# A change to a kernel

A Trainium2 kernel in raw Bass. Each change is traced through the code before it is run; then its result is given, and at the end why.

## The inputs

From the reference program:

~~~python
D_MODEL = 1024
BATCH = 1
SEQ = 256
DEPTH = 1
RET_HEADS = 4
RET_QK_DIM = 128
RET_V_DIM = 256
RET_CHUNK = 128
RET_QK_W = RET_HEADS * RET_QK_DIM
RET_V_W = RET_HEADS * RET_V_DIM
NA_HEADS = 8
NA_HEAD_DIM = 64
NA_W = NA_HEADS * NA_HEAD_DIM
GRID_W = 64
NA_WIN_ROWS = 8
NA_WIN_COLS = 16
NA_Q_BLOCK_COLS = 16
NA_K_BLOCK_COLS = 32
NA_REL_ROWS = 2 * NA_WIN_ROWS - 1
NA_REL_COLS = 2 * NA_WIN_COLS - 1
D_FF = 2816
RMS_EPS = 1e-6
ROPE_BASE = 10000.0
NEG_INF = -1e30
MIX_SPLITS = (RET_QK_W, RET_QK_W, RET_V_W, RET_V_W, NA_W, NA_W, NA_W, D_MODEL, D_MODEL)
MIX_IN_W = sum(MIX_SPLITS)
DEPTH_2 = 2
N_MIXERS = 2
N_A = (DEPTH_2 + 1) // 2
N_B = DEPTH_2 // 2
WIDTH = 3 * D_MODEL // 2
LRU_HEADS = 12
LRU_BLOCK = WIDTH // LRU_HEADS
CONV_A = 4
CONV_B = 3
LRU_C = 8.0
NORM_EPS = 1e-6
_drawn_inputs = setup_inputs
def setup_inputs(seed=0):
    out = dict(first_inputs(seed))
    for name, value in second_inputs(seed + 1).items():
        if name != "x":
            out[name + "_2"] = value
    return out
def setup_inputs(seed=0):
    import zlib
    import numpy as np
    out = dict(_drawn_inputs(seed))
    spreads = {}
    factors = {'na_rel_bias': 8.0,
     'ffn2_post_norm': 3.031,
     'norm_g_2': 3.491,
     'a_conv_b_2': 3.123,
     'a_gate_b_2': 8.0,
     'final_g_2': 2.836}
    for name, (base, spread) in spreads.items():
        noise = np.random.default_rng([zlib.crc32(name.encode()), seed]).standard_normal(out[name].shape)
        drawn = base * np.exp(spread * noise) if base else spread * noise
        out[name] = __import__('jax').numpy.asarray(drawn.astype(out[name].dtype))
    for name, factor in factors.items():
        out[name] = (out[name] * factor).astype(out[name].dtype)
    return out
~~~

## The kernel

This version passes the check below. Parts that the changes do not touch are left out, as marked.

~~~python
from contextlib import ExitStack
import numpy as np
import concourse.bass as bass
from concourse import mybir
F32 = mybir.dt.float32
F32R = mybir.dt.float32r
ALU = mybir.AluOpType
ACT = mybir.ActivationFunctionType
P = 128
S = 256
T = S // P
DM = 1024
KD = DM // P
# ... lines 14 to 16 left out
RH, RQ, RV = 4, 128, 256
NH, ND = 8, 64
GW, GR = 64, S // 64
WIN = 16
QB, KB = 16, 32
NB = GW // QB
KEY0 = [min(max(b * QB - WIN // 2, 0), GW - KB) for b in range(NB)]
KINDS = [0, 1, 1, 2]
UNITS = NH // 2 * NB
REL_R, REL_C = 15, 31
EPS = 1e-6
BIG = 1e30
UNIT = 512
GROUP = 4 * UNIT
RING = 6
STAGES = [("f1_in", 22), ("f1_out", 11), ("mix_in", 26), ("na_out", 2), ("ret_out", 4), ("mix_out", 4),
          ("f2_in", 22), ("f2_out", 11), ("a_in", 12), ("a_out", 6), ("b_in", 24), ("b_out", 6)]
NG = sum(n for _, n in STAGES)
FIRST_GROUP = {name: sum(n for _, n in STAGES[:i]) for i, (name, _) in enumerate(STAGES)}
GROUPS = dict(STAGES)
ACC_READERS = {"f1_in": "V" * 2, "f1_out": "V", "mix_in": "AAAVVAAVVAAAA", "na_out": "V", "mix_out": "V",
               "f2_in": "V" * 2, "f2_out": "V", "a_in": "AA", "a_out": "V", "b_in": "V" * 2, "b_out": "V"}
ACC_ORDER = "".join(ACC_READERS.values())
FIRST_ACC = {}
for _name in ACC_READERS:
    FIRST_ACC[_name] = sum(len(v) for k, v in ACC_READERS.items() if k in FIRST_ACC)
FILL_COUNTS = [("f1_in", 2), ("t1", 4), ("nq", 2), ("nk", 2), ("rq", 2), ("rk", 2), ("rs", 4), ("rp", 4),
               ("yret", 4), ("merged", 4), ("t2", 4), ("f2_in", 2), ("t3", 4),
               ("a_in", 4), ("t4", 4), ("b_in", 12)]
FIRST_FILL = {name: sum(n for _, n in FILL_COUNTS[:i]) for i, (name, _) in enumerate(FILL_COUNTS)}
# ... lines 47 to 53 stand in the diff
B_STRAIGHT, B_PAIRS = 4, 20
RELEASE = []
for _name, _n in STAGES:
    for _g in range(_n):
        if _name in CHUNKS_BEFORE and _g >= STRAIGHT:
            RELEASE.append(("chunk", CHUNKS_BEFORE[_name] + _g - STRAIGHT + 1))
        elif _name == "a_in" and _g >= A_STRAIGHT:
            RELEASE.append(("pair", _g - A_STRAIGHT + 1))
        elif _name == "b_in" and _g >= B_STRAIGHT:
            RELEASE.append(("b_half", 2 * (_g - B_STRAIGHT + 1)))
        elif _name.endswith("_in") and _g % 2 or _name.endswith("_out") and _g == _n - 1:
            if _name == "ret_out":
                RELEASE.append(("ret", T))
            else:
                RELEASE.append(("acc", FIRST_ACC[_name] + (_g // 2 if _name.endswith("_in") else 0) + 1))
        else:
            RELEASE.append(("used", 1 + sum(kind == "used" for kind, _ in RELEASE)))
NORMS = [(0, False, 0.0, None), (1, True, 0.5, "f1_out"), (2, True, 1.0, "mix_out"), (3, True, 0.5, "f2_out"),
         (4, False, 1.0, "a_out"), (5, False, 1.0, "b_out")]
NEXT_GROUP = [FIRST_GROUP[name] for name in ("f1_in", "mix_in", "f2_in", "a_in", "b_in")] + [NG]
class Chain:
    def __init__(self, engine, semaphore):
        self.engine, self.semaphore, self.base, self.n = engine, semaphore, 0, 0
    def __call__(self, instruction):
        instruction.then_inc(self.semaphore, 1)
        self.n += 1
        self.engine.wait_ge(self.semaphore, self.base + self.n)
def build(nc, first_in, weights, x_turned_in, x_in, gain0_in, gains, rot_in, colmask_in, dist_in, decay_in, lam_in, bias_in, gate_w_in,
          gate_b_in, conv_a_in, conv_ab_in, conv_b_in, out):
    with ExitStack() as ctx:
# ... lines 84 to 93 left out
        def sem(name):
            return ctx.enter_context(nc.semaphore(name))
        w_lo = at("w_lo", [P, RING, GROUP], F32R, cursor[0])
        raw = sb("raw", [P, RING, GROUP])
        w_hi = sb("w_hi", [P, RING, GROUP], F32R)
        xT = sb("xT", [P, KD, 2, S], F32R)
        xT_hi, xT_lo = xT[:, :, 0], xT[:, :, 1]
# ... lines 101 to 104 left out
        gain0 = sb("gain0", [P, KD])
# ... lines 106 to 137 left out
        x_turned = at("x_turned", [P, KD // 2, 2, S], F32, temp_at)
# ... lines 139 to 161 left out
        nv_b = [at(f"nv_b{b}", [P, NH * ND], F32, place)
                for b, place in enumerate((area + 49152, area + 51200, area + 64512, temp_at + 2048))]
# ... lines 164 to 190 left out
        landed = [sem(f"landed{i}") for i in range(RING)]
        warm_set = sem("warm_set")
        rstd0_ready = sem("rstd0_ready")
        rstd0_diag_ready = sem("rstd0_diag_ready")
        rstd0_row_full = sem("rstd0_row_full")
        rstd0_row_ready = sem("rstd0_row_ready")
        half_hi, half_lo = sem("half_hi"), sem("half_lo")
        hi_done = sem("hi_done")
        lo_done = sem("lo_done")
        group_used = sem("group_used")
        acc_full = [sem(f"acc_full{t}") for t in range(T)]
        acc_free_act = [sem(f"acc_free_act{t}") for t in range(T)]
        acc_free_dve = [sem(f"acc_free_dve{t}") for t in range(T)]
        gate_ready = [sem(f"gate_ready{t}") for t in range(T)]
        gate_chunk_full = sem("gate_chunk_full")
        chunk_full = sem("chunk_full")
        gate_part = sem("gate_part")
        up_part = sem("up_part")
        gate_summed = sem("gate_summed")
        up_summed = sem("up_summed")
        silu_ready = sem("silu_ready")
        prod_ready = sem("prod_ready")
        chunk_hi = sem("chunk_hi")
        chunk_lo = sem("chunk_lo")
        bank_full = sem("bank_full")
        bank_hi = sem("bank_hi")
        bank_free = sem("bank_free")
        consts_in = sem("consts_in")
        x_landed = [sem(f"x_landed{t}") for t in range(T)]
# ... lines 220 to 226 stand in the diff
        gains_in = sem("gains_in")
        post_std = sem("post_std")
        pre_std = sem("pre_std")
        sqrt_loaded = sem("sqrt_loaded")
        x_ready = sem("x_ready")
        xn_ready = sem("xn_ready")
        act_step = sem("act_step")
        dve_step = sem("dve_step")
        pool_step = sem("pool_step")
        eps_set = sem("eps_set")
        ls_neg = sem("ls_neg")
        ls_exp = sem("ls_exp")
        decay_arg = sem("decay_arg")
        decay_done = sem("decay_done")
        dist_in_s = sem("dist_in_s")
        bias_in_s = [sem(f"bias_in{i}") for i in range(2)]
        bias_ready = sem("bias_ready")
        pad_set = sem("pad_set")
        rot_done = sem("rot_done")
        s_full = sem("s_full")
        s_reduced = sem("s_reduced")
        p_ready = sem("p_ready")
        pT_full = sem("pT_full")
        pT_copied = sem("pT_copied")
        p_scaled = sem("p_scaled")
        nv_spread = sem("nv_spread")
        o_full = sem("o_full")
        y_hi = sem("y_hi")
        y_taken = sem("y_taken")
# ... lines 256 to 287 left out
        stored = sem("stored")
        def wait_acc_free(pe, t, n):
            a = ACC_ORDER[:n].count("A")
            v = n - a
            if a:
                pe.wait_ge(acc_free_act[t], a)
            if v:
                pe.wait_ge(acc_free_dve[t], v)
        def act_frees(t, instruction):
            instruction.then_inc(acc_free_act[t], 1)
        def pair_bank(b):
            return acc[:, b % 4 // 2, b % 2]
        block = ctx.enter_context(nc.Block())
        @block.sync
        def _(sp):
            def load_turned(j):
                sp.dma_start(x_turned[:, j].rearrange("p k q -> p (k q)"), x_turned_in[j]).then_inc(turned_landed[j], 16)
            def spread_nv():
                for t in range(T):
                    sp.wait_ge(acc_free_act[t], ACC_ORDER[:FIRST_ACC["mix_in"] + 3].count("A"))
                for b in range(NB):
                    for r in range(GR):
                        first = r % 2 * GW + KEY0[b]
                        sp.dma_start(nv_b[b][r * KB:(r + 1) * KB, :], nv[first:first + KB, r // 2, :])\
                            .then_inc(nv_spread, 16)
            load_turned(0)
            for j in range(2):
                sp.dma_start(raw[:, 0, j * UNIT:(j + 1) * UNIT], first_in[j]).then_inc(unit_landed[j], 16)
            load_turned(1)
            sp.dma_start(raw[:, 0, 2 * UNIT:].rearrange("p (j n) -> p j n", j=2),
# ... lines 318 to 324 stand in the diff
            for g in range(4, RING):
                sp.dma_start(raw[:, g, :], weights[g - 1]).then_inc(landed[g], 16)
            for g in range(RING, NG):
                kind, n = RELEASE[g - RING]
                sp.wait_ge({"used": group_used, "acc": acc_full[1], "ret": ret_acc_full, "pair": pair_full, "b_half": b_half_full,
                            "chunk": chunk_full}[kind], n)
                sp.dma_start(raw[:, g % RING, :], weights[g - 1]).then_inc(landed[g % RING], 16)
                if g - RING == FIRST_GROUP["mix_in"] + 5:
                    spread_nv()
            for h in range(2):
                sp.wait_ge(xn_ready, 2 * 2 * 5 + h + 1)
                part = slice(h * DM // 2, (h + 1) * DM // 2)
                sp.dma_start(out[0:P, part], tmp[:, 0, part]).then_inc(stored, 16)
            sp.wait_ge(last_out_dve, 1)
            sp.dma_start(out[P:2 * P, DM // 2:], tmp[:, 1, DM // 2:]).then_inc(stored, 16)
            sp.wait_ge(stored, 16 * 2 * T)
        @block.gpsimd
        def _(pool):
            g = nc.gpsimd
            step = Chain(pool, pool_step)
            g.memset(ident[:], 1.0).then_inc(ones_set, 1)
            pool.wait_ge(ones_set, 1)
            g.affine_select(ident[:], ident[:], pattern=[[1, P]], base=0, channel_multiplier=-1,
                            compare_op=ALU.is_equal, fill=0.0).then_inc(ident_ready, 1)
            g.memset(eps1[:], EPS).then_inc(eps_set, 1)
            g.memset(eps4[:], 4 * EPS).then_inc(eps_set, 1)
            g.memset(zero[:], 0.0).then_inc(eps_set, 1)
            def load_gains(n, post, pre):
                if post is not None:
                    pool.dma_start(gain_post[:], gains[post:post + 1, :].partition_broadcast(P)).then_inc(gains_in, 16)
                pool.dma_start(gain_pre[:], gains[pre:pre + 1, :].partition_broadcast(P)).then_inc(gains_in, 16)
            pool.wait_ge(landed[3], 16)
# ... lines 357 to 361 left out
            pool.wait_ge(landed[5], 16)
# ... lines 363 to 369 left out
            pool.wait_ge(xn_ready, 8)
# ... lines 371 to 377 left out
            def mask_bias(s):
# ... lines 379 to 383 left out
                g.tensor_tensor(bias_m[:, s % 2], bias_raw[:, s % 2],
                                colmask[:, KINDS[s % NB]].unsqueeze(1).to_broadcast([P, GR, KB]), ALU.add).then_inc(bias_ready, 1)
# ... lines 386 to 396 left out
            pool.wait_ge(xn_ready, 12)
# ... lines 398 to 400 left out
            pool.wait_ge(xn_ready, 16)
# ... lines 402 to 408 left out
            pool.wait_ge(xn_ready, 20)
            load_gains(5, None, 8)
        @block.scalar
        def _(act):
# ... lines 413 to 415 left out
            def round_group(g):
                act.wait_ge(landed[g % RING], 16 * (g // RING + 1))
                a.activation(w_hi[:, g % RING], raw[:, g % RING], ACT.Copy).then_inc(hi_done, 1)
# ... lines 419 to 422 left out
            def take_hi(stage_name, n, dst, bank, source=None, scale=1.0):
                act.wait_ge(bank_full, FIRST_FILL[stage_name] + n + 1)
                a.activation(dst, source if source is not None else aux[:, bank], ACT.Copy, scale=scale)\
                    .then_inc(bank_hi, 1)
            def norm(n, post, factor, stage_name):
                def root(t, which):
                    c = which * 2 + t
                    scale = rstd0[:, t:t + 1] if n == 1 and which == 0 else 1.0
                    step(a.activation(tmp[:, t], acc[:, t] if which == 0 else x[:, t], ACT.Square, scale=scale,
                                      accum_out=sumsq[:, c:c + 1]))
                    a.activation(std[:, c:c + 1], sumsq[:, c:c + 1], ACT.Sqrt, bias=eps1[:], scale=1.0 / DM)\
# ... lines 434 to 441 left out
                    else:
                        act.wait_ge(acc_free_dve[t], ACC_ORDER[:FIRST_ACC[stage_name] + 1].count("V"))
                    root(t, 1)
                def parts(t):
                    if n == 5:
                        return
                    for h in range(2):
                        take_hi(f"t{n}", 2 * t + h, xT_hi[:, 4 * h:4 * h + 4, t * P:(t + 1) * P], 2 * t + h,
                                source=aux[:, 2 * t + h].rearrange("p (c q) -> p c q", c=4))
                after = NEXT_GROUP[n]
                round_to(after + 2)
                first(0)
                second(0)
                round_to(after + 3)
                parts(0)
                first(1)
                round_to(after + 4)
                second(1)
                parts(1)
            def load_sqrt():
                a.activation(spare[:], zero[:], ACT.Sqrt).then_inc(sqrt_loaded, 1)
                loads[0] += 1
                act.wait_ge(sqrt_loaded, loads[0])
            loads = [0]
            def opening():
                def token_sums(t):
                    act.wait_ge(x_landed[t], 16)
                    step(a.activation(prod[:].rearrange("p a t n -> p (a t n)"), x[:, t], ACT.Square,
                                      accum_out=sumsq[:, 2 + t:3 + t]))
# ... lines 471 to 489 stand in the diff
                x_hi(3)
                round_half(1, 0)
                round_half(1, 1)
                split[0] = 2
                round_to(4)
                for t in range(T):
                    token_sums(t)
            act.dma_start(gain0[:], gain0_in).then_inc(gain0_landed, 16)
            act.wait_ge(eps_set, 3)
            load_sqrt()
            opening()
            def swiglu(which, normed):
                st = f"{which}_in"
                g0, c0, f0 = FIRST_GROUP[st], FIRST_ACC[st], FIRST_FILL[st]
                prods0 = ACC_ORDER[:c0].count("V")
                def silu(j, par, t):
                    act.wait_ge(acc_full[t], c0 + 1 + j)
                    if not (isinstance(j, int) and j == 0 and prods0 == 0):
                        act.wait_ge(acc_free_dve[t], prods0 + j)
                    if prods0 == 0:
                        if isinstance(j, int) and j == 0:
                            act.wait_ge(rstd0_ready, T)
                        a.activation(silu_g[:, t], acc[:, t, par, 0:256], ACT.Silu, scale=rstd0[:, t:t + 1])\
                            .then_inc(gate_ready[t], 1)
                    else:
                        a.activation(silu_g[:, t], acc[:, t, par, 0:256], ACT.Silu).then_inc(gate_ready[t], 1)
                def hidden_hi(j, par):
                    act.wait_ge(bank_full, f0 + 1 + j)
                    dst = hT_hi[:, bass.ds(2 * j, 2), :] if not isinstance(j, int) else hT_hi[:, 2 * j:2 * j + 2, :]
                    a.activation(dst, aux[:, par].rearrange("p (c q) -> p c q", c=2), ACT.Copy).then_inc(bank_hi, 1)
                c_before = CHUNKS_BEFORE[st]
                def gate_second_part(n):
# ... lines 522 to 524 left out
                    a.activation(gate_c[:, n % 2], acc[:, n % 2, 0, S:2 * S], ACT.Copy).then_inc(gate_part, 1)
                def up_second_part(n):
                    act.wait_ge(chunk_full, c_before + n + 1)
                    a.activation(prod_c[:, n % 2], acc[:, n % 2, 1, S:2 * S], ACT.Copy).then_inc(up_part, 1)
# ... lines 529 to 531 left out
                def chunk_round(n):
                    act.wait_ge(prod_ready, c_before + n + 1)
                    a.activation(hT_hi[:, STRAIGHT + n, :], prod_c[:, n % 2], ACT.Copy).then_inc(chunk_hi, 1)
# ... lines 535 to 547 left out
                if g0 == 0:
                    act.wait_ge(rstd0_row_full, 1)
                    a.activation(rstd0_row[:], aux[:, 2, 0:S], ACT.Copy).then_inc(rstd0_row_ready, 1)
# ... lines 551 to 567 left out
            def exp_step(s):
# ... lines 569 to 571 left out
                a.activation(prob[:, s % 2], neg_s[:, s % 2], ACT.Exp, bias=neg_max[:, s:s + 1], scale=-1.0,
                             accum_out=prob_sum[:, s:s + 1]).then_inc(p_ready, 1)
            def pair_hi(p):
# ... lines 575 to 577 left out
                for e in range(2):
                    i = a.activation(ynaT_hi[64 * e:64 * e + 64, p, :], aux[64 * e:64 * e + 64, 3, e * S:(e + 1) * S],
                                     ACT.Copy)
# ... lines 581 to 591 left out
            for c in range(13):
                for t in range(T):
# ... lines 594 to 598 left out
                    if c < 2:
                        if c:
                            act.wait_ge(bank_full, FIRST_FILL["nq"] + t + 1)
                        i = a.activation(stage[:, t], source, ACT.Copy, scale=ND ** -0.5 if c == 0 else 1.0)
                        act_frees(t, i)
                    elif c == 2:
                        act_frees(t, a.activation(nv[:, t], source, ACT.Copy))
                    elif c in (5, 6):
                        act_frees(t, a.activation(rv[:, t, (c - 5) * 512:(c - 4) * 512], source, ACT.Copy))
                    elif c in (7, 8):
                        i = a.activation(y_ret[:, t, (c - 7) * 512:(c - 6) * 512], source, ACT.Tanh, scale=0.5)
                        i.then_inc(gate_ready[t], 1)
                    elif c >= 9:
                        dst, col = (m_ret, c - 9) if c < 11 else (m_na, c - 11)
                        act_frees(t, a.activation(dst[:, t, col * 512:(col + 1) * 512], source, ACT.Tanh, scale=0.5))
# ... lines 614 to 623 left out
                    if slot == 22:
                        a.activation(ret_std[:], ret_sumsq[:], ACT.Sqrt, bias=eps4[:], scale=4.0 / RV)\
# ... lines 626 to 633 left out
            for t in range(T):
                for h in range(2):
                    take_hi("merged", 2 * t + h, xT_hi[:, 4 * h:4 * h + 4, t * P:(t + 1) * P], 2 * t + h,
                            source=aux[:, 2 * t + h].rearrange("p (c q) -> p c q", c=4), scale=0.5)
# ... lines 638 to 644 left out
            def conv_start(f):
# ... lines 646 to 650 left out
                for k in range(2):
                    ch = 2 * f + k
                    a.activation(u[:, ch], source[:, k * S:(k + 1) * S], ACT.Identity,
                                 bias=conv_ab[:, ch:ch + 1], scale=conv_a[:, ch, 3:4]).then_inc(conv_head, 1)
            def gates_of(ch):
                act.wait_ge(g_full, ch + 1)
                for k in range(2):
                    i = a.activation(ri[:, ch, k], aux[:, 2 + ch % 2, k * S:(k + 1) * S],
                                     ACT.Tanh if k else ACT.Sigmoid, bias=gate_b[:, ch, k:k + 1],
                                     scale=0.5 if k else 1.0)
                    if k == 1:
                        i.then_inc(g_taken, 1)
            def exp_tanh(ch):
                act.wait_ge(g_taken, ch + 1)
                a.activation(av[:, ch], ri[:, ch, 0], ACT.Exp, scale=lrate[:, ch:ch + 1]).then_inc(et_ready, 1)
                a.activation(ri[:, ch, 0], ri[:, ch, 0], ACT.Tanh, scale=lrate_half[:, ch:ch + 1]).then_inc(et_ready, 1)
            def gated_hi(n):
                act.wait_ge(yg_ready, n + 1)
                a.activation(yT_hi[:, 2 * n:2 * n + 2, :], yg[n].rearrange("p (c q) -> p c q", c=2), ACT.Copy)\
                    .then_inc(bank_hi, 1)
            def root(m):
                act.wait_ge(et_ready, 8 * (m + 1))
                a.activation(ri[:, 4 * m:4 * m + 4, 0], ri[:, 4 * m:4 * m + 4, 0], ACT.Sqrt,
                             bias=zero[:], scale=-1.0).then_inc(mult_ready, 1)
            def stage_columns(c, t):
                act.wait_ge(acc_full[t], c0 + c + 1)
                act_frees(t, a.activation(a_stage[c][:, t], acc[:, t, c], ACT.Copy))
            def gate_tanh(p):
                act.wait_ge(pair_full, p + 3)
                a.activation(yg[p], pair_bank(p + 2), ACT.Tanh, scale=0.5).then_inc(gate_tanh_ready, 1)
# ... lines 681 to 739 left out
            def b_gates(j, par, t):
# ... lines 741 to 743 left out
                a.activation(b_gate[:, t, P:2 * P], acc[:, t, par, 3 * P:4 * P], ACT.Copy).then_inc(gate_ready[t], 1)
            def b_hi(j, par):
                act.wait_ge(b_y_ready, 1 + j)
                dst = yT_hi[:, j, :] if isinstance(j, int) else yT_hi[:, bass.ds(j, 1), :].rearrange("p a q -> p (a q)")
                a.activation(dst, b_y[:, par], ACT.Copy).then_inc(bank_hi, 1)
            def b_second_parts(n):
                for half in range(2):
                    act.wait_ge(b_half_full, 2 * n + half + 1)
                    a.activation(b_parts[:, n % 2, half], acc[:, n % 2, half, S:2 * S], ACT.Copy)\
# ... lines 753 to 777 left out
            def final_norm():
                act.wait_ge(acc_free_dve[0], ACC_ORDER[:FIRST_ACC["b_out"] + 1].count("V"))
                step(a.activation(tmp[:, 0], x[:, 0], ACT.Square, accum_out=sumsq[:, 2:3]))
                a.activation(std[:, 2:3], sumsq[:, 2:3], ACT.Sqrt, bias=eps1[:], scale=1.0 / DM).then_inc(pre_std, 1)
# ... lines 782 to 787 left out
                a.activation(std[:, 3:4], half_sums[:, 1:2], ACT.Sqrt, bias=half_bias[:], scale=1.0 / DM)\
# ... lines 789 to 791 left out
                a.activation(tmp[:, 1, 0:DM // 2], x_scaled[:, 0], ACT.Identity, bias=zero[:], scale=rstd[:, 3:4])\
# ... lines 793 to 797 left out
        def _(dve):
# ... lines 799 to 801 left out
            def low_group(g, slot):
                dve.wait_ge(hi_done, g + 1)
                v.tensor_tensor(w_lo[:, slot], raw[:, slot], w_hi[:, slot].bitcast(F32), ALU.subtract)\
# ... lines 805 to 809 left out
            def low_half(g, half):
                assert split[0] == g
                slot, part = g % RING, slice(half * GROUP // 2, (half + 1) * GROUP // 2)
# ... lines 813 to 816 left out
                i = v.tensor_tensor(w_lo[:, slot, part], raw[:, slot, part], w_hi[:, slot, part].bitcast(F32),
                                    ALU.subtract)
# ... lines 819 to 823 left out
            def take_lo(stage_name, q, dst, hi, source, scale=None):
                dve.wait_ge(bank_hi, FIRST_SPLIT[stage_name] + q + 1)
                if scale is None:
                    i = v.tensor_tensor(dst, source, hi.bitcast(F32), ALU.subtract)
                else:
                    i = v.scalar_tensor_tensor(dst, source, scale, hi.bitcast(F32), ALU.mult, ALU.subtract)
                i.then_inc(bank_free, 1)
            def norm(n, post, factor, stage_name):
                posts = {1: 0, 2: 1, 3: 2}
                after = NEXT_GROUP[n]
                for t in range(T):
# ... lines 835 to 837 left out
                    if post:
                        dve.wait_ge(post_std, 2 * posts[n] + t + 1)
                        step(v.reciprocal(rstd[:, t:t + 1], std[:, t:t + 1]))
                        if n == 1:
                            step(v.tensor_tensor(rstd[:, t:t + 1], rstd[:, t:t + 1], rstd0[:, t:t + 1], ALU.mult))
                        i = v.scalar_tensor_tensor(tmp[:, t], acc[:, t].rearrange("p h n -> p (h n)"),
                                                   rstd[:, t:t + 1], gain_post[:], ALU.mult, ALU.mult)
                        i.then_inc(acc_free_dve[t], 1)
                        dve.wait_ge(acc_free_dve[t], ACC_ORDER[:FIRST_ACC[stage_name] + 1].count("V"))
                        v.scalar_tensor_tensor(x[:, t], tmp[:, t], factor, x[:, t], ALU.mult, ALU.add)\
                            .then_inc(x_ready, 1)
                    else:
                        dve.wait_ge(acc_full[t], FIRST_ACC[stage_name] + 1)
                        v.tensor_tensor(x[:, t], acc[:, t].rearrange("p h n -> p (h n)"), x[:, t], ALU.add)\
                            .then_inc(acc_free_dve[t], 1)
                    if t == 1:
                        low_to(after + 4)
                    dve.wait_ge(pre_std, 2 * n + t + 1)
                    step(v.reciprocal(rstd[:, 2 + t:3 + t], std[:, 2 + t:3 + t]))
                    for h in range(2):
                        part = slice(h * 512, (h + 1) * 512)
                        v.scalar_tensor_tensor(tmp[:, t, part], x[:, t, part], rstd[:, 2 + t:3 + t],
                                               gain_pre[:, part], ALU.mult, ALU.mult).then_inc(xn_ready, 1)
                    if n < 5:
                        for h in range(2):
                            cols = slice(t * P, (t + 1) * P)
                            take_lo(f"t{n}", 2 * t + h, xT_lo[:, 4 * h:4 * h + 4, cols],
                                    xT_hi[:, 4 * h:4 * h + 4, cols],
                                    aux[:, 2 * t + h].rearrange("p (c q) -> p c q", c=4))
# ... lines 867 to 898 stand in the diff
                low_half(1, 1)
                low_to(4)
                for t in range(T):
                    dve.wait_ge(pre_std, t + 1)
                    v.reciprocal(rstd0[:, t:t + 1], std[:, 2 + t:3 + t]).then_inc(rstd0_ready, 1)
                dve.wait_ge(rstd0_ready, T)
                for t in range(T):
                    if t == 0:
                        dve.wait_ge(ident_ready, 1)
                    v.tensor_scalar(rstd0_diag[:, t], ident[:], rstd0[:, t:t + 1], None, ALU.mult)\
                        .then_inc(rstd0_diag_ready, 1)
            v.memset(warm[:], 1.0).then_inc(warm_set, 1)
            opening()
            log_gamma = ls[1]
            def rates():
                dve.wait_ge(consts_in, 16 * 8)
                step(v.tensor_scalar(ls[2][:], logit[:], -1.0, None, ALU.mult))
                v.tensor_tensor(ls[0][:], logit[:], ls[2][:], ALU.min).then_inc(ls_neg, 1)
                dve.wait_ge(ls_exp, 1)
                step(v.tensor_scalar(ls[2][:], ls[1][:], 2.0, None, ALU.add))
                step(v.reciprocal(ls[3][:], ls[2][:]))
                step(v.tensor_tensor(ls[2][:], ls[1][:], ls[3][:], ALU.mult))
                step(v.tensor_tensor(ls[3][:], ls[2][:], ls[2][:], ALU.mult))
                step(v.tensor_scalar(ls[4][:], ls[3][:], 1.0 / 17, None, ALU.mult))
                for k in (15, 13, 11, 9, 7, 5, 3):
                    step(v.scalar_tensor_tensor(ls[4][:], ls[4][:], 1.0 / k, ls[3][:], ALU.add, ALU.mult))
                step(v.scalar_tensor_tensor(ls[4][:], ls[4][:], 1.0, ls[2][:], ALU.add, ALU.mult))
                step(v.tensor_scalar(ls[0][:], logit[:], 0.0, None, ALU.min))
                step(v.scalar_tensor_tensor(ls[1][:], ls[4][:], -2.0, ls[0][:], ALU.mult, ALU.add))
# ... lines 928 to 930 left out
            def swiglu(which):
# ... lines 932 to 940 left out
                def hidden_lo(j, par):
                    chunks = slice(2 * j, 2 * j + 2) if isinstance(j, int) else bass.ds(2 * j, 2)
                    dve.wait_ge(bank_hi, q0 + 1 + j)
                    v.tensor_tensor(hT_lo[:, chunks, :], aux[:, par].rearrange("p (c q) -> p c q", c=2),
                                    hT_hi[:, chunks, :].bitcast(F32), ALU.subtract).then_inc(bank_free, 1)
# ... lines 946 to 965 left out
                def chunk_low(n):
                    dve.wait_ge(chunk_hi, c_before + n + 1)
                    v.tensor_tensor(hT_lo[:, STRAIGHT + n, :], prod_c[:, n % 2], hT_hi[:, STRAIGHT + n, :].bitcast(F32),
                                    ALU.subtract).then_inc(chunk_lo, 1)
# ... lines 970 to 998 left out
            def copy_fill(name, n, copies):
                dve.wait_ge(bank_full, FIRST_FILL[name] + n + 1)
                for k, (dst, src) in enumerate(copies):
# ... lines 1002 to 1005 left out
            def rotate(t, par, n):
                source = acc[:, t, par].rearrange("p (h s i) -> p h s i", h=RH, s=2)
                turned = rot_b[:, t].rearrange("p (h s i) -> p h s i", h=RH, s=2)
                v.tensor_tensor(stage[:, t].rearrange("p (a i) -> p a i", a=2 * RH),
                                acc[:, t, par].rearrange("p (a i) -> p a i", a=2 * RH),
                                rot[:, t, 0:1].to_broadcast([P, 2 * RH, 64]), ALU.mult)
                v.tensor_tensor(turned[:, :, 0], source[:, :, 1], rot[:, t, 2:3].to_broadcast([P, RH, 64]), ALU.mult)
                i = v.tensor_tensor(turned[:, :, 1], source[:, :, 0], rot[:, t, 1:2].to_broadcast([P, RH, 64]),
                                    ALU.mult)
                i.then_inc(acc_free_dve[t], 1)
            for c in range(13):
                for t in range(T):
# ... lines 1018 to 1051 left out
                    if c in (7, 8):
                        dve.wait_ge(gate_ready[t], 2 + c - 6)
                        part = y_ret[:, t, (c - 7) * 512:(c - 6) * 512]
                        v.scalar_tensor_tensor(part, part, 1.0, acc[:, t, par], ALU.add, ALU.mult)\
# ... lines 1056 to 1076 left out
                    if 0 <= s < UNITS:
# ... lines 1078 to 1081 left out
                        v.tensor_tensor_reduce(out=neg_s[:, s % 2], in0=aux[:, 1, 0:P],
                                               in1=bias_m[:, s % 2].rearrange("p a q -> p (a q)"), scale=-1.0,
                                               scalar=3e38, op0=ALU.add, op1=ALU.min,
                                               accum_out=neg_max[:, s:s + 1]).then_inc(s_reduced, 1)
                    if 0 <= s - 2 < UNITS and (s - 2) % NB == NB - 1:
                        p = (s - 2) // NB
                        dve.wait_ge(y_hi, p + 1)
                        for e in range(2):
                            rows, cols = slice(64 * e, 64 * e + 64), slice(e * S, (e + 1) * S)
                            i = v.tensor_tensor(ynaT_lo[rows, p, :], aux[rows, 3, cols],
                                                ynaT_hi[rows, p, :].bitcast(F32), ALU.subtract)
                        i.then_inc(y_taken, 1)
                    if 18 <= slot < 22:
                        h = slot - 18
                        dve.wait_ge(ret_sq, h + 1)
                        for tt in range(T):
                            part = y_ret[:, tt, h * RV:(h + 1) * RV]
                            i = v.tensor_tensor(part, part, aux[:, 0, tt * RV:(tt + 1) * RV], ALU.mult)
# ... lines 1100 to 1102 left out
                    if slot == 22:
                        dve.wait_ge(ret_std_s, 1)
                        step(v.reciprocal(ret_rstd[:], ret_std[:]))
                        for tt in range(T):
                            for h in range(RH):
                                part = y_ret[:, tt, h * RV:(h + 1) * RV]
                                i = v.tensor_scalar(part, part, ret_rstd[:, tt, h:h + 1], None, ALU.mult)
                            i.then_inc(y_ret_ready, 1)
                    if slot in (24, 25):
                        tt = slot - 24
                        cols = slice(tt * P, (tt + 1) * P)
                        for h in range(2):
                            chunks = slice(4 * h, 4 * h + 4)
# ... lines 1116 to 1123 left out
            for t in range(T):
# ... lines 1125 to 1128 left out
                for h in range(2):
                    part = slice(h * 512, (h + 1) * 512)
                    step(v.scalar_tensor_tensor(m_ret[:, t, part], m_ret[:, t, part], 1.0, aux[:, 2 * t + h],
                                                ALU.add, ALU.mult))
                    v.tensor_tensor(m_ret[:, t, part], m_ret[:, t, part], m_na[:, t, part], ALU.add)\
# ... lines 1134 to 1138 left out
                for h in range(2):
                    cols, chunks = slice(t * P, (t + 1) * P), slice(4 * h, 4 * h + 4)
                    take_lo("merged", 2 * t + h, xT_lo[:, chunks, cols], xT_hi[:, chunks, cols], heads_of(2 * t + h),
                            scale=0.5)
# ... lines 1143 to 1157 left out
            def with_rate(m):
                four = slice(4 * m, 4 * m + 4)
# ... lines 1160 to 1163 left out
            def scans(m):
                four = slice(4 * m, 4 * m + 4)
# ... lines 1166 to 1180 left out
            def gated_lo(n):
                dve.wait_ge(bank_hi, FIRST_SPLIT["gate"] + n + 1)
                v.tensor_tensor(yT_lo[:, 2 * n:2 * n + 2].rearrange("p c q -> p (c q)"), yg[n],
                                yT_hi[:, 2 * n:2 * n + 2].rearrange("p c q -> p (c q)").bitcast(F32), ALU.subtract)\
                    .then_inc(y_low, 1)
            def both_parts(g):
                assert split[0] == g
                dve.wait_ge(landed[g % RING], 16 * (g // RING + 1))
                v.tensor_copy(w_hi[:, g % RING], raw[:, g % RING]).then_inc(hi_done, 1)
# ... lines 1190 to 1254 left out
            def b_lo(j, par):
                dve.wait_ge(bank_hi, q0 + 1 + j)
                one = (slice(j, j + 1) if isinstance(j, int) else bass.ds(j, 1))
                v.tensor_tensor(yT_lo[:, one, :].rearrange("p a q -> p (a q)"), b_y[:, par],
                                yT_hi[:, one, :].rearrange("p a q -> p (a q)").bitcast(F32), ALU.subtract)\
                    .then_inc(bank_free, 1)
            def b_sums(n):
                for half in range(2):
                    dve.wait_ge(b_part_copied, 2 * n + half + 1)
                    part = b_parts[:, n % 2, half]
                    i = v.tensor_tensor(part, acc[:, n % 2, half, 0:S], part, ALU.add)
# ... lines 1266 to 1309 left out
            def final_norm():
# ... lines 1311 to 1317 left out
                for h in range(2):
                    part = slice(h * DM // 2, (h + 1) * DM // 2)
                    v.scalar_tensor_tensor(tmp[:, 0, part], x[:, 0, part], rstd[:, 2:3], gain_pre[:, part],
                                           ALU.mult, ALU.mult).then_inc(xn_ready, 1)
                for h in range(2):
                    part = slice(h * DM // 2, (h + 1) * DM // 2)
# ... lines 1324 to 1327 left out
                    v.tensor_tensor(x[:, 1, part], acc[:, 1, h], x[:, 1, part], ALU.add).then_inc(x_half_ready, 1)
                    dve.wait_ge(x_half_ready, h + 1)
                    v.tensor_tensor(x_scaled[:, h], x[:, 1, part], gain_pre[:, part], ALU.mult)\
# ... lines 1331 to 1334 left out
                            .then_inc(half_bias_ready, 1)
                dve.wait_ge(pre_std, 2 * 5 + 2)
                v.reciprocal(rstd[:, 3:4], std[:, 3:4]).then_inc(last_rstd, 1)
                dve.wait_ge(last_rstd, 1)
                dve.wait_ge(x_scaled_ready, 2)
                v.tensor_scalar(tmp[:, 1, DM // 2:], x_scaled[:, 1], rstd[:, 3:4], None, ALU.mult)\
                    .then_inc(last_out_dve, 1)
            final_norm()
        @block.tensor
        def _(pe):
            m = nc.tensor
            def product(dst, hi, lo, k, t, slot, unit, first, last):
                cols = slice(t * P, (t + 1) * P)
                w = slice(unit * UNIT, (unit + 1) * UNIT)
                m.matmul(dst, hi[:, k, cols], w_hi[:, slot, w], start=first, stop=False)
                m.matmul(dst, hi[:, k, cols], w_lo[:, slot, w], start=False, stop=False)
                return m.matmul(dst, lo[:, k, cols], w_hi[:, slot, w], start=False, stop=last)
            def keep_warm(times):
                for _ in range(times):
                    m.matmul(acc[:, 1, 1, 0:256], warm[:, 0:P], warm[:, P:P + 256], start=True, stop=True)
            def opening():
                def products(xT, w, g, t, units):
                    for unit in units:
                        k = 4 * g + unit
                        i = m.matmul(acc[:, t, 0], xT[:, k, t * P:(t + 1) * P], w[:, g, unit * UNIT:(unit + 1) * UNIT],
                                     start=k == 0 and xT is xT_hi and w is w_hi,
                                     stop=k == KD - 1 and w is w_lo)
                    return i
                pe.wait_ge(warm_set, 1)
# ... lines 1364 to 1373 stand in the diff
                    pe.wait_ge(unit_lo, j + 1)
                    for t in range(T):
                        products(xT_hi, w_lo, 0, t, (j,))
                for g, units in ((0, (2, 3)), (1, (0, 1)), (1, (2, 3))):
                    n = 2 * g + units[0] // 2
                    if units[0]:
# ... lines 1380 to 1389 stand in the diff
                        pe.wait_ge(lo_done, g + 1)
                    else:
                        pe.wait_ge(half_lo, g)
                    for t in range(T):
                        i = products(xT_hi, w_lo, g, t, units)
                        if n == 3:
                            i.then_inc(acc_full[t], 1)
                    if n == 1:
                        i.then_inc(group_used, 1)
                for half in range(2):
                    pe.wait_ge(lo_done, half + 3)
                    for t in range(T):
                        for unit in range(4):
                            i = product(acc[:, t, 1], xT_hi, xT_lo, 4 * half + unit, t, 2 + half, unit,
                                        half == 0 and unit == 0, half == 1 and unit == 3)
                        if half:
                            i.then_inc(acc_full[t], 1)
                        if half and t == 0:
                            pe.wait_ge(rstd0_diag_ready, T)
                            for k in range(T):
                                i = m.matmul(aux[:, 2, k * P:(k + 1) * P], warm[:, 0:P], rstd0_diag[:, k],
                                             start=True, stop=True)
                            i.then_inc(rstd0_row_full, 1)
                    if half == 0:
                        i.then_inc(group_used, 1)
            def column_tile(g, par, t, before_half=None):
                for half in range(2):
                    if before_half:
                        before_half(half)
                    if t == 0:
                        pe.wait_ge(lo_done, g + (half + 1))
                    for unit in range(4):
                        i = product(acc[:, t, par], xT_hi, xT_lo, 4 * half + unit, t, (g + half) % RING, unit,
# ... lines 1423 to 1428 left out
            def out_tile(st, n, t, hi, lo, chunks, target, done, between=None):
# ... lines 1430 to 1438 left out
                if n == chunks // 2 - 1:
                    i.then_inc(*done(t))
# ... lines 1441 to 1452 left out
            def norm_transposes(n):
                def run(t):
                    for h in range(2):
                        pe.wait_ge(xn_ready, 4 * n + 2 * t + h + 1)
# ... lines 1457 to 1494 left out
            def swiglu(which, n):
# ... lines 1496 to 1510 left out
                def chunk(c):
# ... lines 1512 to 1517 left out
                    for half in range(2):
                        dst = acc[:, c % 2, half]
                        for k in range(KD):
                            w = slice(2 * P * k + P * half, 2 * P * k + P * (half + 1))
# ... lines 1522 to 1654 left out
            for t in range(T):
                wait_acc_free(pe, t, FIRST_ACC["mix_out"])
                for n in range(4):
                    pe.wait_ge(bank_free, FIRST_FILL["merged"] + 2 * t + n // 2 + 1)
                    out_tile("mix_out", n, t, xT_hi, xT_lo, KD, acc_target, lambda t: (acc_full[t], 1),
# ... lines 1660 to 1688 left out
            def pair_product(b, half):
# ... lines 1690 to 1697 left out
                for k in range(KD):
                    w = slice(2 * P * k + P * half, 2 * P * k + P * (half + 1))
                    m.matmul(dst, w_hi[:, slot, w], xT_hi[:, k, :], start=k == 0, stop=False)
                    m.matmul(dst, w_hi[:, slot, w], xT_lo[:, k, :], start=False, stop=False)
                    i = m.matmul(dst, w_lo[:, slot, w], xT_hi[:, k, :], start=False, stop=k == KD - 1)
# ... lines 1703 to 1732 left out
            def b_pair(n):
# ... lines 1734 to 1739 left out
                for half in range(2):
                    dst = acc[:, n % 2, half]
                    for k in range(KD):
                        w = slice(2 * P * k + P * half, 2 * P * k + P * (half + 1))
# ... lines 1744 to 1755 left out
def _stream(inputs):
    def columns(w, order):
        w = w.reshape(KD, P, -1)[:, :, order]
        w = w.reshape(2, 4, P, order.shape[0], UNIT).transpose(3, 0, 2, 1, 4)
        return w.reshape(-1, P, GROUP)
    def pairs(w, order):
        w = w.reshape(KD, P, -1)[:, :, order]
        return w.transpose(2, 1, 0, 3).reshape(-1, P, GROUP)
    def rows(w):
        return w.reshape(-1, 2, P, DM).transpose(0, 2, 1, 3).reshape(-1, P, GROUP)
# ... lines 1766 to 1795 left out
def kernel(**inputs):
# ... lines 1797 to 1812 left out
    arrays = {
        "first_in": stream[0].reshape(P, 4, UNIT).transpose(1, 0, 2),
        "weights": stream[1:],
# ... lines 1816 to 1841 left out
~~~

## The check

Each version is built for the chip and then run in the instruction-level simulator with its race detector on. The run must end, and the outputs must be finite and agree with the reference within bounds. A version can fail by a data race, a semaphore race, a deadlock, NaN or inf, wrong values, a read of memory that it has not written, or a refusal by the build. The simulator fills memory that was never written with NaN and refuses most reads of bytes that still belong to an earlier tile.

## Change 1, to the kernel above

~~~diff
--- before.py
+++ after.py
@@ -47,7 +47,7 @@
 SPLIT_COUNTS = [("f1_in", 2), ("t1", 4), ("yret", 4), ("merged", 4), ("t2", 4),
                 ("f2_in", 2), ("t3", 4), ("gate", 6), ("t4", 4), ("b_in", 12)]
 FIRST_SPLIT = {name: sum(n for _, n in SPLIT_COUNTS[:i]) for i, (name, _) in enumerate(SPLIT_COUNTS)}
-WARM = 14
+WARM = 9
 STRAIGHT, CHUNKS = 4, 18
 CHUNKS_BEFORE = {"f1_in": 0, "f2_in": CHUNKS}
 A_STRAIGHT, A_PAIRS = 4, 8
@@ -220,7 +220,8 @@
         turned_landed = [sem(f"turned_landed{j}") for j in range(KD // 2)]
         unit_landed = [sem(f"unit_landed{j}") for j in range(2)]
         unit_hi, unit_lo = sem("unit_hi"), sem("unit_lo")
-        turned_hi, turned_lo = sem("turned_hi"), sem("turned_lo")
+        turned_hi = sem("turned_hi")
+        part_landed = sem("part_landed")
         ones_set = sem("ones_set")
         ident_ready = sem("ident_ready")
         gain0_landed = sem("gain0_landed")
@@ -318,7 +319,10 @@
                          first_in[2:4].rearrange("j p n -> p j n")).then_inc(landed[0], 16)
             for j in range(2, KD // 2):
                 load_turned(j)
-            for g in range(1, 4):
+            for half, done in enumerate((part_landed, landed[1])):
+                part = slice(half * GROUP // 2, (half + 1) * GROUP // 2)
+                sp.dma_start(raw[:, 1, part], weights[0][:, part]).then_inc(done, 16)
+            for g in range(2, 4):
                 sp.dma_start(raw[:, g, :], weights[g - 1]).then_inc(landed[g], 16)
             for t in range(T):
                 sp.dma_start(x[:, t], x_in[t * P:(t + 1) * P, :]).then_inc(x_landed[t], 16)
@@ -471,19 +475,23 @@
                     a.activation(std[:, 2 + t:3 + t], sumsq[:, 2 + t:3 + t], ACT.Sqrt, bias=eps1[:], scale=1.0 / DM)\
                         .then_inc(pre_std, 1)
                 def x_hi(j):
-                    act.wait_ge(xn_ready, j + 1)
-                    a.activation(xT_hi[:, 2 * j:2 * j + 2, :], x_turned[:, j], ACT.Copy).then_inc(turned_hi, 1)
+                    act.wait_ge(turned_landed[j], 16)
+                    for e in range(2):
+                        k = 2 * j + e
+                        a.activation(xT_hi[:, k, :], x_turned[:, j, e], ACT.Identity, scale=gain0[:, k:k + 1])\
+                            .then_inc(turned_hi, 1)
                 def round_unit(j):
                     act.wait_ge(unit_landed[j], 16)
                     part = slice(j * UNIT, (j + 1) * UNIT)
                     a.activation(w_hi[:, 0, part], raw[:, 0, part], ACT.Copy).then_inc(unit_hi, 1)
                 def round_half(g, half):
                     part = slice(half * GROUP // 2, (half + 1) * GROUP // 2)
-                    act.wait_ge(landed[g], 16)
+                    act.wait_ge(part_landed if (g, half) == (1, 0) else landed[g], 16)
                     a.activation(w_hi[:, g, part], raw[:, g, part], ACT.Copy)\
                         .then_inc(hi_done if half else half_hi, 1)
                 round_unit(0)
                 round_unit(1)
+                act.wait_ge(gain0_landed, 16)
                 x_hi(1)
                 round_half(0, 1)
                 x_hi(2)
@@ -867,32 +875,27 @@
                     if t == 0:
                         low_to(after + 3)
             def opening():
-                def scaled(j):
-                    dve.wait_ge(turned_landed[j], 16)
-                    v.tensor_tensor(x_turned[:, j], x_turned[:, j],
-                                    gain0[:, 2 * j:2 * j + 2].unsqueeze(2).to_broadcast([P, 2, S]), ALU.mult)\
-                        .then_inc(xn_ready, 1)
                 def x_lo(j):
-                    dve.wait_ge(turned_hi, j + 1)
-                    v.tensor_tensor(xT_lo[:, 2 * j:2 * j + 2, :], x_turned[:, j],
-                                    xT_hi[:, 2 * j:2 * j + 2, :].bitcast(F32), ALU.subtract).then_inc(turned_lo, 1)
+                    for e in range(2):
+                        k = 2 * j + e
+                        dve.wait_ge(turned_hi, k + 1)
+                        i = v.scalar_tensor_tensor(xT_lo[:, k, :], x_turned[:, j, e], gain0[:, k:k + 1],
+                                                   xT_hi[:, k, :].bitcast(F32), ALU.mult, ALU.subtract)
+                    i.then_inc(xn_ready, 1)
                 def low_unit(j):
                     dve.wait_ge(unit_hi, j + 1)
                     part = slice(j * UNIT, (j + 1) * UNIT)
                     v.tensor_tensor(w_lo[:, 0, part], raw[:, 0, part], w_hi[:, 0, part].bitcast(F32), ALU.subtract)\
                         .then_inc(unit_lo, 1)
                 dve.wait_ge(gain0_landed, 16)
-                scaled(0)
-                dve.wait_ge(xn_ready, 1)
-                v.tensor_copy(xT_hi[:, 0:2, :], x_turned[:, 0]).then_inc(turned_hi, 1)
+                dve.wait_ge(turned_landed[0], 16)
+                v.tensor_tensor(xT_hi[:, 0:2, :], x_turned[:, 0], gain0[:, 0:2].unsqueeze(2).to_broadcast([P, 2, S]),
+                                ALU.mult).then_inc(turned_hi, 2)
                 x_lo(0)
                 low_unit(0)
-                scaled(1)
                 low_unit(1)
                 x_lo(1)
                 low_half(0, 1)
-                scaled(2)
-                scaled(3)
                 x_lo(2)
                 x_lo(3)
                 low_half(1, 0)
@@ -1364,10 +1367,10 @@
                 keep_warm(WARM)
                 for j in range(2):
                     pe.wait_ge(unit_hi, j + 1)
-                    pe.wait_ge(turned_hi, 1)
+                    pe.wait_ge(turned_hi, 2)
                     for t in range(T):
                         products(xT_hi, w_hi, 0, t, (j,))
-                    pe.wait_ge(turned_lo, 1)
+                    pe.wait_ge(xn_ready, 1)
                     for t in range(T):
                         products(xT_lo, w_hi, 0, t, (j,))
                 for j in range(2):
@@ -1380,10 +1383,10 @@
                         pe.wait_ge(hi_done, g + 1)
                     else:
                         pe.wait_ge(half_hi, g)
-                    pe.wait_ge(turned_hi, n + 1)
+                    pe.wait_ge(turned_hi, 2 * n + 2)
                     for t in range(T):
                         products(xT_hi, w_hi, g, t, units)
-                    pe.wait_ge(turned_lo, n + 1)
+                    pe.wait_ge(xn_ready, n + 1)
                     for t in range(T):
                         products(xT_lo, w_hi, g, t, units)
                     if units[0]:
~~~

### Trace

1. The hunks, in order.
 - `WARM` goes from 14 to 9: fewer dummy matmuls into `acc[:, 1, 1, 0:256]`.
 - `turned_lo` goes and `part_landed` comes; the semaphore total is unchanged.
 - On the sync queue, `weights[0]` is loaded into `raw[:, 1]` as two halves, signalling `part_landed` and `landed[1]`.
 - On ScalarE, `x_hi(j)` now waits on `turned_landed[j]`, scales by `gain0` itself, and adds 1 to `turned_hi` per chunk k. `round_half(1, 0)` waits on `part_landed`. A `gain0_landed` wait precedes `x_hi(1)`.
 - On VectorE, `scaled` is removed. Chunk pair 0 is multiplied straight into `xT_hi` with `then_inc(turned_hi, 2)`. `x_lo` recomputes the product per chunk and adds 1 to `xn_ready` per pair.
 - On TensorE, the waits become `turned_hi` at 2 and `2 * n + 2`, and `xn_ready` at 1 and `n + 1`.

2. Warm-up. `keep_warm(9)` reads `warm`, guarded by `pe.wait_ge(warm_set, 1)`, and writes a bank that a later `start=True` product overwrites on the same engine. No semaphore counts these matmuls. Closed.

3. Does the split load break the `landed[1]` count? With GROUP = 2048, half 0 is columns 0..1023 and raises `part_landed` to 16; half 1 is columns 1024..2047 and raises `landed[1]` to 16. Group 7 raises it to 32, and the generic wait `16 * (g // RING + 1)` asks for 32 there. So one increment of 16 per pass remains.
 `round_half(1, 0)` selects `part_landed`, and `round_half(1, 1)` selects `landed[1]`. Each in-flight DMA has its own semaphore, so neither can fill the other's count. The refill of slot 1 at g = 7 uses RELEASE[1] = ("acc", 1), which is `acc_full[1]` at 1, raised after n == 3; TensorE has by then waited on `half_lo` and `lo_done`, both after the VectorE reads of `raw`. Closed.

4. Is the new ScalarE operand legal and written? `a.activation(xT_hi[:, k, :], x_turned[:, j, e], ACT.Identity, scale=gain0[:, k:k + 1])` reads [128, 256] in SBUF with a [128, 1] per-partition scale. The Trainium skill's ScalarE page allows per-partition pointer scales. The same form without a bias stands in the Silu call with `scale=rstd0[:, t:t + 1]`. `gain0` is guarded by `act.wait_ge(gain0_landed, 16)`, and `x_turned[:, j]` by `act.wait_ge(turned_landed[j], 16)`. Closed.

5. Are the low parts right? VectorE's `scalar_tensor_tensor(xT_lo[:, k, :], x_turned[:, j, e], gain0[:, k:k + 1], xT_hi[:, k, :].bitcast(F32), ALU.mult, ALU.subtract)` gives x·gain − hi, with operands in the order used in `norm`. `x_turned` is no longer scaled in place, so the gain is applied once. For k = 0, 1 hi comes from the VectorE multiply, for k = 2..7 from ScalarE. Values are right if each read follows its write.

6. Is `xn_ready` still 4 after the opening? Each of `x_lo(0)` to `x_lo(3)` adds 1, total 4, replacing four `scaled` increments. `norm_transposes(n)` waits at `4 * n + 2 * t + h + 1`, so n = 1 starts at 5. Only VectorE increments it in the printed lines. TensorE waits 1, then 2, 3, 4 for n = 1, 2, 3. The increment sits on the second chunk's instruction only, with both on one strict-FIFO engine. Closed.

7. `turned_hi`: totals first. VectorE adds 2 for pair 0. ScalarE adds 1 each for k = 2, 3, 4, 5, 6, 7. The end value is 8. TensorE's last wait, n = 3, is `2 * 3 + 2` = 8. VectorE's last, k = 7, is 8. The counts close, so there is no deadlock from them.
 The increment of 2 on a compute instruction departs from the Trainium skill's quick reference, which says compute semaphores increment by 1. That statement may be a convention or a build limit; the printed lines do not settle it.

8. Who can bring `turned_hi` to 2? Two engines increment it, so their order matters.
 - VectorE waits `gain0_landed` and `turned_landed[0]`, then multiplies and adds 2.
 - ScalarE runs `round_unit(0)` and `round_unit(1)`, which wait on `unit_landed[0]` and `unit_landed[1]`, then waits `gain0_landed`, then runs `x_hi(1)`, waiting `turned_landed[1]`.
 None of ScalarE's waits is on anything VectorE raises. Before these it waits only `eps_set` (GpSimd) and `sqrt_loaded` (its own). So two increments for k = 2, 3 may land while VectorE's multiply is unfinished, and `turned_hi` reads 2 with `xT_hi[:, 0:2]` unwritten.

9. Does DMA order close this? The sync queue issues `load_turned(0)`, the two units, then `load_turned(1)`, so pair 0 usually lands first. The Trainium skill's DMA page says completion is not FIFO per issuing engine, and in any case `turned_landed[0]` landing does not show that VectorE has finished. Timing helps; nothing orders it.

10. Did the earlier code close it? `x_hi(1)` waited `xn_ready` at 2, raised by `scaled(1)`. VectorE issued `scaled(1)` after `x_lo(0)`, which waited `turned_hi` at 1, that is, until pair 0 was complete. The chain ordered VectorE's increment before every ScalarE increment. Removing `scaled` removed that chain, and the new `turned_landed[j]` wait replaces only its data half.

11. Which waits are exposed? VectorE's `dve.wait_ge(turned_hi, 1)` and `(…, 2)` in `x_lo(0)` can be met by k = 2 and k = 3. The skill's VectorE page says program order does not make a same-engine read-after-write safe, so `x_lo(0)` needs that wait to mean its own producer. TensorE's `pe.wait_ge(turned_hi, 2)`, before `products(xT_hi, w_hi, 0, t, (0,))`, is exposed the same way. It also waits `unit_hi`, raised by ScalarE, which says nothing of VectorE.
 The later waits at 3 and 4 are likewise mixed counts: ScalarE can supply 4 of its 6 increments by k = 5.

12. Weighing. The load split, the scale operand, the arithmetic and the final counts hold. The increment of 2 leaves a small doubt at the build. The decisive fault is `turned_hi`, incremented by VectorE and ScalarE with no ordering between them, so the waits at 1 and 2 can be met by different increments. The resulting unordered accesses to `xT_hi[:, 0:2]` follow from that same wait. With typical timing values would come out right, so the race detector is the likely finder, and the forecast is a semaphore race.

Verdict before the run: it fails with a semaphore race (chance of passing: 7 in 100).

### Result

The version failed with a semaphore race.

~~~text
SemaphoreRace: Activation (I-656) increments semaphore 148:turned_hi from 2 to 3 and is not ordered after DVE (I-1869)'s wait for it >= 1, which can be met by DVE (I-1867) (incremented it to 2) and also by this update: on hardware the wait may pass after either.
~~~

## Trying a fix

Steps 8, 10 and 11 found it. DVE (I-1867) raises `turned_hi` to 2; Activation (I-656), from `x_hi(1)`, can meet DVE (I-1869)'s wait for >= 1. ScalarE's increments must be ordered after VectorE's; one wait before `x_hi(1)` covers every waiter without another semaphore.

~~~diff
--- before.py
+++ after.py
@@ -493,4 +493,5 @@
                 round_unit(1)
                 act.wait_ge(gain0_landed, 16)
+                act.wait_ge(turned_hi, 2)
                 x_hi(1)
                 round_half(0, 1)
~~~

VectorE alone can now bring `turned_hi` to 2. All six ScalarE increments follow that one, so the waits at 1 and 2 have one source, and the waits up to 8 count increments in ScalarE's order. VectorE's multiply waits only on `gain0_landed` and `turned_landed[0]`, so no cycle arises and no count changes. The remaining risk is a second fault in left-out lines, such as the waits inside `low_half`, that this race hid. Chance of passing: 88 in 100.

The patched version passed the check.

The pass confirms that one wait for 2 before `x_hi(1)` is enough, and no second fault showed, in `low_half` or elsewhere; the patched version was not run on a chip. It cures the fault by ordering ScalarE's increments after VectorE's multiply. It gives up their overlap: `x_hi(1)` needs no data from pair 0. A separate semaphore for pair 0, with its waits renumbered in `x_lo` and TensorE's opening, would keep that overlap.

## Why change 1 failed

An increment that a wait did not count is safe when it is ordered after that wait, or after the increments that the wait counted. Before the change, ScalarE's wait for `xn_ready` at 2, behind VectorE's own `x_lo(0)`, gave that order.

A run on a chip can go wrong: VectorE or TensorE could read `xT_hi[:, 0:2]` before it is written. How often was not run.

The trace in hindsight. Steps 8 to 10 decided it, and step 11 names the wait in the message.

Step 11's count "ScalarE can supply 4 of its 6 increments by k = 5" is right, and the waits at 3 and 4 are mixed counts, but they do not expose their data as the waits at 1 and 2 do. VectorE adds 2 in all, so a count of 3 needs at least ScalarE's k = 2 and a count of 4 its k = 3, and these are the chunks that those waits guard.

Step 7's doubt about an increment of 2 is settled for the build and the simulator: the patched version keeps `.then_inc(turned_hi, 2)` and passed.

To carry over. When a change removes the step that fed one engine's wait, check whether that wait also ordered two engines' increments of a shared semaphore; if it did and a wait on that semaphore relied on it, put an order back with another wait or give each producer its own semaphore.
